# A change to a kernel

A Trainium2 kernel in raw Bass. Each change is traced through the code before it is run; then its result is given, and at the end why.

## The inputs

From the reference program:

~~~python
D_MODEL = 1024
BATCH = 1
SEQ = 512
DEPTH = 1
SSM_HEADS = 16
SSM_HEAD_DIM = 64
SSM_D_INNER = SSM_HEADS * SSM_HEAD_DIM
SSM_GROUPS = 2
SSM_STATE = 128
SSM_CONV_DIM = SSM_D_INNER + 2 * SSM_GROUPS * SSM_STATE
GDN_HEADS = 8
GDN_HEAD_K = 128
GDN_HEAD_V = 128
GDN_K_DIM = GDN_HEADS * GDN_HEAD_K
GDN_V_DIM = GDN_HEADS * GDN_HEAD_V
GDN_QKV_DIM = 2 * GDN_K_DIM + GDN_V_DIM
CONV_K = 4
CHUNK = 64
FFN_HIDDEN = -(-8 * D_MODEL // (3 * 256)) * 256
EPS = 1e-6
IN_SPLIT_SIZES = (SSM_D_INNER, SSM_CONV_DIM, SSM_HEADS,
                  GDN_QKV_DIM, GDN_V_DIM, GDN_HEADS, GDN_HEADS,
                  D_MODEL, D_MODEL)
IN_DIM = sum(IN_SPLIT_SIZES)
IN_SPLIT_IDX = tuple(int(i) for i in np.cumsum(IN_SPLIT_SIZES)[:-1])
_first_inputs = first_inputs
_narrow_inputs = first_inputs
HEAD_DIM = 64
RWKV_HEADS = 8
D_RWKV = RWKV_HEADS * HEAD_DIM
DECAY_LORA = 64
ICLR_LORA = 64
DECAY_SCALE = 0.606531
GN_EPS = 64e-5
ATT_HEADS = 8
D_ATT = ATT_HEADS * HEAD_DIM
def setup_inputs(seed=0):
    out = dict(first_inputs(seed))
    for name, value in second_inputs(seed + 1).items():
        if name != "x":
            out[name + "_2"] = value
    for name, value in third_inputs(seed + 2).items():
        if name != "x":
            out[name + "_3"] = value
    return out
def setup_inputs(seed=0):
    import zlib
    import numpy as np
    out = dict(_drawn_inputs(seed))
    spreads = {}
    factors = {'ssm_d': 3.338,
     'norm_w_2': 2.877,
     'w0_2': 3.382,
     'w_up_2': 3.684,
     'a0_2': 3.372,
     'a_up_2': 7.892,
     'k_k_2': 7.904,
     'r_k_2': 3.453,
     'gn_w_2': 6.388,
     'gn_b_2': 6.539,
     'q_gain_2': 8.0,
     'k_gain_2': 8.0,
     'w_b_out_2': 2.73,
     'ffn1_norm_3': 3.192,
     'mix_norm_3': 3.055,
     'a_ln_gain_3': 8.0,
     'a_ln_bias_3': 8.0,
     'a_b_s_3': 3.826,
     'b_q_norm_3': 6.55,
     'b_k_norm_3': 7.897,
     'b_lambda_q1_3': 64.0,
     'b_lambda_q2_3': 200.0,
     'b_lambda_k2_3': 8.0,
     'b_subln_3': 13.289,
     'ffn2_norm_3': 3.156}
    for name, (base, spread) in spreads.items():
        noise = np.random.default_rng([zlib.crc32(name.encode()), seed]).standard_normal(out[name].shape)
        drawn = base * np.exp(spread * noise) if base else spread * noise
        out[name] = __import__('jax').numpy.asarray(drawn.astype(out[name].dtype))
    for name, factor in factors.items():
        out[name] = (out[name] * factor).astype(out[name].dtype)
    return out
~~~

## The kernel

This version passes the check below. Parts that the changes do not touch are left out, as marked.

~~~python
import itertools
import math
from collections import namedtuple
import numpy as np
import concourse.bass as bass
from concourse import mybir
from contextlib import ExitStack
F32 = mybir.dt.float32
F32R = mybir.dt.float32r
I32 = mybir.dt.int32
ALU = mybir.AluOpType
ACT = mybir.ActivationFunctionType
AX = mybir.AxisListType
MUL, ADD, SUB, MAX, MIN = ALU.mult, ALU.add, ALU.subtract, ALU.max, ALU.min
# ... lines 15 to 49 left out
    at, n = {}, 0
    for k, v in c.items():
        at[k] = (n, n + v.shape[1])
# ... lines 53 to 77 left out
class Signal:
    def __init__(self, sem):
        self.sem, self.n, self.when, self.table = sem, 0, {}, None
    def begin(self):
        self.table, self.when, self.n = self.when if self.when else None, {}, 0
    def up(self, *event):
        self.n += 1
        if event:
            self.when[event] = self.n
        return self.sem, 1
    def now(self):
        return self.sem, self.n
    def at(self, *event):
        if self.table is None:
            return self.sem, 0
        return self.sem, self.table[event]
class Stage:
    def __init__(self, make, name):
        self.pe, self.dve, self.act, self.pool = (Signal(make(f"{name}_{e}")) for e in ("pe", "dve", "act", "pool"))
    def begin(self):
# ... lines 98 to 102 left out
    def wait_ge(self, sem, value):
        if value > self.had.get(id(sem), 0):
            self.had[id(sem)] = value
            if self.eng is not None:
                self.eng.wait_ge(sem, value)
# ... lines 108 to 117 left out
def v3(ap):
# ... lines 119 to 126 left out
SQ = (69, 70, 71)
FS = (60, 61, 62, 63)
FT, RB = (66, 67), 68
# ... lines 130 to 132 left out
K_CUM, K_TM, K_LAST, K_END, K_ECUM = 16, 17, 18, 19, 20
XS = tuple(range(21, 33))
XD = tuple(range(33, 41))
# ... lines 136 to 141 stand in the diff
AGAIN = (4, 5)
GG = (37, 38, 39, 40, 63, 64, 65, 66)
QKV = ((46, 47, 48), (49, 50, 52), (59, 60, 61))
XORD = (8, 9, 10, 11, 0, 1, 2, 3, 4, 5, 6, 7)
WD, UPW = 16, 17
MASK = (18, 19, 20, 21)
IQ, IK, IX_RL, IX_X = (22, 23, 24, 25), 26, (27, 28), 29
# ... lines 149 to 162 left out
NB = (7, 7, 7, 6, 7, 7, 7)
# ... lines 164 to 174 left out
for p in range(4):
    b, xyz = (RS0, RS1)[p % 2], ((2, 3, 4), (5, 6, 7))[p % 2]
    RP[p] = Duo(*xyz, f"gw{p % 2}", r=b, k=b + 1, v=b + 2, lw=b + 3, a=b + 4, c=b + 5, kk=b + 6, m=b + 7, W=b + 8,
                 sq=b + 16, mat=((b + 9, b + 9, b + 3, b + 5), (b + 10, b + 10, b + 8, b + 16)),
# ... lines 179 to 201 left out
PAIR = {
# ... lines 203 to 218 left out
CONV = {
# ... lines 220 to 227 left out
SEG = {k: [[(x[0], float(x[1:])) for x in part.split("|")] for part in v.split()] for k, v in dict(
    dense="p1.36", sums="p.32 v2.0 s.69", xd="p.43 v.68", bt="p.43 s.6", cb="p.86 v.68", st0="v1.7", st="p.86 v1.14",
    ch="p.23 v.68", che="s2.1", cm="v.75|g1.3", sz="s.6 v.69", sy="p1.6 v1.6", sn1="s.63", sn1p="p.25", sn2="v2.7", sn2p="p.45", sn3="v.74",
    pair="s.63 v.75", hq="p.86", hqs="s1.2", hn="v6.9", hnp="p.43", hn2="s.6", hg="p.23 v1.38 s1.23", hb="p.23 v1.5",
    hu="p1.72 v1.38", i0="g1.3|p.43 s.6 v1.5", il="p.55 s.6", ix="p.43 v.69", iu="p.43 s.6", ip="p.55 v.69", it="p.43 s.6", iq="g1.28", im="p.55 v.69",
    in_="p.55 v.65", hk="p.5 v2.0", hs1="p.22 v.35", hs2="p.22 s.28", hs3="p.54 v.33", ho="s.36", hon="v4.0",
    hos="p.43", ho2="v.74", hz="s.6 v.69", conv="s.72 v2.24", conv2="s.63 v.75", gate="s.6", branch="v.7", part="v1.4", sh="s.69 v.74", wd="s.63",
    ru="p1.2 s1.37", r1="v2.3 s.63", r1p="p.2", r2="v2.6", r2p="p1.72", r3="v2.3", r3p="p.86", r3b="v1.38", r4="v4.4|s1.9",
    rm="p1.1 v1.38", rt="p.43 s.6", rz="g1.05", s1="p.43 s.27", s2="p.22 v.29", s4="p.43 v1.0", s3="p.54", ry1a="s.6",
    ry1="p.86 v.69", ry2a="s.62", ry2="p.2", ry2n="v2.6", ry3p="p1.72", ry3="v3.0", rg="s.63", ixp="s.6", ixw="p.05 v.2",
# ... lines 238 to 243 stand in the diff
OPENERS = ("ixw", "ixs", "gvt", "gs")
IN_SIGHT, FIRST = 12, 40.0
def tiles(name, j, *after):
    return [("dense", name, j, c) for c in range(-(-WTS[name][1] // CH))] + list(after)
# ... lines 248 to 253 stand in the diff
    "st0": lambda g, c: [("xd", 4 * g + 3), ("sums", 4)] + [("st", g, c - 1) if c else ("cb", g)],
    "st": lambda g, c: [("st0", g, c)] + ([("sy", 3)] if g else []),
    "ch": lambda F, hh: [("sums", 4)] + ([("che", F - 1, hh)] if F else []) + ([("sy", F - 2)] if F >= 2 else []),
# ... lines 257 to 290 left out
    "an1": lambda *u: [("an0",) + u], "an2": lambda *u: [("an1",) + u], "an2p": lambda *u: [("an2",) + u, ("av",) + u],
    "an3": lambda *u: [("an2p",) + u], "frq": lambda h: [("an1", "f", h)], "fr": lambda h: [("an3", "f", h)],
# ... lines 293 to 299 stand in the diff
}
def other(kind, n, v):
# ... lines 302 to 313 left out
def after(s, last):
    out = AFTER[s[0]](*s[1:]) if s[0] in AFTER else [last] if last else []
    if s[0] == "sa" and s[2] == "d" and s[1]:
# ... lines 317 to 322 stand in the diff
        return [("hs3", j, 3)]
    if name == "pa" and j >= 13:
# ... lines 325 to 341 left out
    if name == "b_proj":
        return [("pair", "ydiff", h) for h in range(6)]
    if name == "a_proj":
        return [("pair", "yg", f) for f in range(4)]
    if name == "in3" and 16 <= j < 20:
        return [("gn2", 3)] + ([("pair", "yg", j - 18)] if j >= 18 else [])
# ... lines 348 to 354 stand in the diff
        for s in f:
            dense[-1].append([s]) if s[0] == "dense" and s[3] == 0 else dense[-1][-1].append(s)
    units = [[u if isinstance(u, list) else [u] for u in c] for c in chains]
    every = {s for f in fills for s in f} | {s for c in units for u in c for s in u}
    wants, evacuates = {}, {}
    for c in units:
        before = None
# ... lines 362 to 379 left out
    def length(s):
        if s not in tail:
            tail[s] = 0.0
            tail[s] = sum(max(x[1] for x in part) + 0.15 for part in SEG[s[0]]) + max((length(x) for x in gives[s]), default=0.0)
# ... lines 384 to 390 stand in the diff
    bound, pieces, pending = None, [], [list(f) for f in dense]
    count = [0]
# ... lines 393 to 505 left out
    out.sort()
    return [(e, s) for _, _, e, s in out]
# ... lines 508 to 514 stand in the diff
def inversion(v, levels):
    out = [("i0",) + v]
    for lev in range(3):
# ... lines 518 to 551 left out
def norm(n, head=()):
    first = [("nsum", 2, 7), ("nsum", 3, 7), ("rms2",)] if n == 3 else [("nsum", n, 7), ("rms", n)]
    return first + [("rmsp", n)] + list(head) + [("h", n, k) for k in range(9)]
# ... lines 555 to 564 left out
def ffn(f, down, n, ada=False):
    out = []
    g, g0, u, u0, m = FFN[f]
    done = 0
    for j in range(NFF):
        if j == 0:
            one, two = tiles(g, g0) + [("nsum", m, 7), ("rms", m)], tiles(u, u0) + [("rmsp", m), ("rb", m), ("ffg", f, 0), ("ffs", f, 0)]
        else:
            one, two = tiles(g, g0 + j, ("ffg", f, j)), [("ffs", f, j)] + tiles(u, u0 + j)
# ... lines 574 to 591 left out
def followed(name, gname, g0, x, m, tag):
    out = []
    for j in range(8):
        out += tiles(name, j, ("branch", name, j, gname, g0 + j, x[j], m[j])) + [("pair", tag, j - 2)] * (j > 1)
    return out + [("pair", tag, 6), ("pair", tag, 7)]
def attention_in(u):
# ... lines 598 to 608 stand in the diff
            after = [(k, F + 1, hh) for k in ("ch", "che") for hh in range(2)] if F % 4 < 3 else []
            out += ([(k, F, hh) for k in ("ch", "che") for hh in range(2)] if F % 4 == 0 else []) + [("cm", F, 0), ("cm", F, 1), tiles("s_z", F, ("sz", F))]
            out += after + [("sy", F)] + ([("xd", F + 4)] if g == 0 else [])
        return out
    def normed(g):
        out = []
        for f in range(4):
            out += [("sn1", g, f), ("sn1p", g, f)]
        return (out + [("sn2", g), ("sn2p", g)] + [("sn3", 4 * g + f) for f in range(4)]
                + [("pair", "yssm", 4 * g + f) for f in range(4)])
    chain = [tiles("small", 0)] + [("sums", n) for n in range(5)]
    for g in range(2):
        chain += [("bt", g), ("cb", g)] + ([("xd", f) for f in range(4)] if g == 0 else [])
# ... lines 622 to 628 stand in the diff
    heads = [[s for h in range(a, 8, 2) for s in gdn_head(h)] for a in range(2)]
    O += weave(heads + [[("pair", "ygdn", h) for h in range(4)]], sum([convs("qkv", range(3 * h, 3 * h + 3)) for h in range(2, 8)], []), rest)
    O += [("pair", "ygdn2", h) for h in range(4)]
    O += wide(followed("p_gdn2", "gate_g", 0, GG, M1, "m1") + residual("w_out", 1))
    O += ffn(0, "ff_dn", 2, True)
# ... lines 634 to 644 left out
    first = pa(1, 5, 9) + tiles("ik", 0, ("ixp", "ik", 0)) + [s for j in range(4) for s in tiles("iq", j, ("ixp", "iq", j))]
# ... lines 646 to 675 left out
def order_of_panels(steps):
    panel = [panel_of(s[1], s[2], CH * s[3]) for e, s in steps if "p" in e and first_of_panel(s)]
    out, loads, done, n = [], [], 0, 0
# ... lines 679 to 696 left out
    bank, before, had, pool, n = {}, {}, {}, (0, 1), 0
# ... lines 698 to 722 left out
ON_PE = [s for e, s in ORDER if "p" in e]
TURN = turns(ON_PE)
BANK, BEFORE = banks(ON_PE)
# ... lines 726 to 729 left out
def build(nc, D, out):
    with ExitStack() as stack:
# ... lines 732 to 735 left out
        CN, PC, X = sbuf("CN", [128, NCN]), sbuf("PC", [128, NPC]), sbuf("X", [128, 8, 512])
# ... lines 737 to 740 left out
        sbuf("tiles", [128, NT * 512])
        tile = [nc.alloc_sbuf_tensor_at(f"t{i}", [128, 512], F32, offset=base + 2048 * i)[:, :] for i in range(NT)]
        rounded = [nc.alloc_sbuf_tensor_at(f"u{i}", [128, 512], F32R, offset=base + 2048 * i)[:, :] for i in range(NT)]
        bank = [stack.enter_context(nc.psum_tensor(f"bank{i}", [128, 512], F32))[:, :] for i in range(8)]
        small, n = {}, 0
# ... lines 746 to 750 left out
        def t(i):
            return tile[i]
        def r(i):
            return rounded[i]
# ... lines 755 to 763 left out
        def kcols(i):
            return t(i)[:, 0:256].rearrange("p (t c) -> p t c", t=4)
# ... lines 766 to 768 left out
        s_l = {k: semaphore(f"s_load_{k}") for k in ("up", "gmlp", "diff")}
# ... lines 770 to 785 left out
        def x_ready(n, k):
            if n == 0:
                return s_x[k // 2], 16
            return RS.dve.at("got", {1: "w_out", 2: "ff_dn", 3: "ff_dn", 4: "w_o", 5: "f1d", 6: "out3"}[n], k)
        def x_before(name, j):
            return ()
        def gain(n, k):
            if n == 3:
                return small["gc"][:, k:k + 1]
            return P({0: "norm_mix_w", 1: "norm_ffn_w", 4: "ffn1_norm", 5: "mix_norm", 6: "ffn2_norm"}[n], k)
# ... lines 796 to 843 left out
        def att_room(u):
            h = u[1]
            if u[0] == "d":
                if h < 2:
                    return [RW.dve.at("y", h + 2), PR.dve.at("lo", "yr", h + 2)]
                return [PN.pe.at("dense", "a_out", 7), RW.dve.at("y", 2), RW.dve.at("y", 3)]
            return [DF.dve.at("y", h - 4)] if h >= 4 else [GM.dve.at("y", 3)] if h >= 2 else []
        def att_slot(u):
            h = u[1]
            if u[0] == "d":
# ... lines 854 to 860 stand in the diff
                    return r(2 * k), r(2 * k + 1)
                tag = TAG[name]
                w.wait_ge(*PR.dve.at("lo", tag, k))
                return r(PAIR[tag][1][k]), r(PAIR[tag][2][k])
            def dense(name, j, c):
                KT, cols = WTS[name][1:]
                b = bank[BANK[name, j]]
                if c == 0 and BEFORE[name, j] is not None:
                    w.wait_ge(*free(*BEFORE[name, j]))
                for k in range(CH * c, min(CH * c + CH, KT)):
                    key = panel_of(name, j, k)
# ... lines 872 to 878 stand in the diff
                    e.matmul(b[0:cols, :], wh, lo, start=False, stop=False)
                    i = e.matmul(b[0:cols, :], wl, hi, start=False, stop=(k == KT - 1))
                    if k % 8 == 7 or k == KT - 1:
                        i.then_inc(*PN.pe.up("used", key))
# ... lines 883 to 919 left out
            def nsum(n, k):
                w.wait_ge(s_c, 16)
                if k == 6:
                    w.wait_ge(*NM.dve.at("acc", n, 6))
                    token_sum(bank[NB[n]], t(SA[n][0]), 1, True, False).then_inc(*NM.pe.up("sum", n, 6))
                else:
                    w.wait_ge(*NM.act.at("sq", n, 7))
                    token_sum(bank[NB[n]], t(SA[n][2]), 1, False, True).then_inc(*NM.pe.up("sum", n, 7))
            def rmsp(n):
                w.wait_ge(*NM.dve.at("y", n))
                if n == 3:
                    p_ = parts["gw0"]
                    spread(bank[NB[3]], p_[:, 4:8], p_[:, 12:16]).then_inc(*NM.pe.up("r", 3))
                    spread(bank[NB[2]], p_[:, 0:4], p_[:, 8:12]).then_inc(*NM.pe.up("r", 2))
                else:
                    spread(bank[NB[n]], parts["nw"][:, 0:4], parts["nw"][:, 4:8]).then_inc(*NM.pe.up("r", n))
            def scaled(n):
                w.wait_ge(*NM.dve.at("xs", 7))
            def sums(n):
                raw, tm = t(SUMS[0]), t(K_TM)
# ... lines 940 to 959 left out
            def bt(g):
# ... lines 961 to 1142 left out
            def ixs(qb, h):
                W_ = 128 * (qb + 1)
# ... lines 1145 to 1279 left out
            def sa(qb, *u):
                q = AS[u]
                W_ = 128 * (qb + 1)
# ... lines 1283 to 1345 left out
            do = dict(dense=dense, nsum=nsum, rmsp=rmsp, scaled=scaled, sums=sums, xd=xd, bt=bt, cb=cb, st=st, ch=ch, sy=sy,
# ... lines 1347 to 1353 left out
        def vector(e, w):
# ... lines 1355 to 1374 left out
            def newton_parts(g, x, xc, y, v, hi, lo, part=None, limit=None):
# ... lines 1376 to 1398 left out
                e.scalar_tensor_tensor(out=hi, in0=v, scalar=1.5, in1=xc, op0=ADD, op1=MUL).then_inc(*g.up())
                e.scalar_tensor_tensor(out=y, in0=v, scalar=1.5, in1=xc, op0=ADD, op1=MUL).then_inc(*g.up())
                w.wait_ge(*g.now())
                e.tensor_tensor(lo, y, hi.bitcast(F32), SUB).then_inc(*g.up())
            def acc(n, k):
                w.wait_ge(*NM.act.at("sq", n, k))
                if k >= 2:
                    w.wait_ge(*NM.dve.at("acc", n, k - 1))
                s = t(SA[n][0])
                e.tensor_tensor(s, s, t(SA[n][1 + k % 2]), ADD).then_inc(*NM.dve.up("acc", n, k))
            def rms2():
                q = small["gw0"]
                hi, lo = parts["gw0"][:, 0:8], parts["gw0"][:, 8:16]
                w.wait_ge(*NM.pe.at("sum", 2, 7))
                e.tensor_scalar(q[:, 0:4], bank[NB[2]][:, 0:4], 1.0 / 1024, 1e-6, MUL, ADD).then_inc(*NM.dve.up())
# ... lines 1414 to 1421 left out
            def rms(n):
                q = small["nw"]
                w.wait_ge(*NM.pe.at("sum", n, 7))
                e.tensor_scalar(q[:, 0:4], bank[NB[n]][:, 0:4], 1.0 / 1024, 1e-6, MUL, ADD).then_inc(*NM.dve.up())
                newton_parts(NM.dve, q[:, 0:4], q[:, 4:8], q[:, 8:12], q[:, 12:16], parts["nw"][:, 0:4], parts["nw"][:, 4:8])
# ... lines 1427 to 1439 stand in the diff
                    if n == 3:
                        e.scalar_tensor_tensor(out=r(2 * k - 1), in0=t(SQ[(k - 1) % 3]), scalar=small["mod"][:, k - 1:k],
                                               in1=r(2 * k - 2).bitcast(F32), op0=ADD, op1=SUB).then_inc(*NM.dve.up("lo", n, k - 1))
# ... lines 1443 to 1448 stand in the diff
                                       op1=SUB).then_inc(*NM.dve.up("lo", n, k))
            def xscale(n, k):
                w.wait_ge(*NM.pe.at("r", n))
                e.scalar_tensor_tensor(out=X[:, k, :], in0=X[:, k, :], scalar=P("final_norm_w", k), in1=bank[NB[n]], op0=MUL,
                                       op1=MUL).then_inc(*NM.dve.up("xs", k))
            def pair(tag, k):
                src, hi, lo = PAIR[tag]
                w.wait_ge(*PR.act.at("hi", tag, k))
                e.tensor_tensor(r(lo[k]), t(src[k]), r(hi[k]).bitcast(F32), SUB).then_inc(*PR.dve.up("lo", tag, k))
            def ffg(f, j):
                name, j0 = FFN[f][0], FFN[f][1]
                w.wait_ge(*PN.pe.at("dense", name, j0 + j))
                w.wait_ge(*NM.act.at("rb", FFN[f][4]))
                if j >= 4:
                    w.wait_ge(*PR.dve.at("lo", f"hid{f}", j - 4))
                e.tensor_tensor(t(FS[j % 4]), bank[BANK[name, j0 + j]], t(RB), MUL).then_inc(*FF.dve.up("got", name, j0 + j))
            def ffs(f, j):
# ... lines 1466 to 1469 left out
                e.scalar_tensor_tensor(out=s, in0=s, scalar=0.5, in1=bank[NB[FFN[f][4]]], op0=MUL, op1=MUL).then_inc(*FF.dve.up("sr", f, j))
            def ffu(f, j):
                name, j0 = FFN[f][2], FFN[f][3]
                s = t(FS[j % 4])
                w.wait_ge(*PN.pe.at("dense", name, j0 + j))
                w.wait_ge(*FF.dve.at("sr", f, j))
                e.tensor_tensor(s, s, bank[BANK[name, j0 + j]], MUL).then_inc(*FF.dve.up("got", name, j0 + j))
            def res(name, j):
                scale = small["hm"][:, j:j + 1] if name == "w_o" else None if name == "ff_dn" else 0.5
                b = bank[BANK[name, j]]
                w.wait_ge(*PN.pe.at("dense", name, j))
# ... lines 1481 to 1487 left out
            def conv(which, j):
                wname, nt = CONV[which][0], CONV[which][2]
                name, gj = CONV[which][3](j)
                b, c = bank[BANK[name, gj]], t(CT[j % 2])
                w.wait_ge(*CV.act.at("c0", which, j))
                for s in (1, 2, 3):
                    if s > 1:
                        w.wait_ge(*CV.dve.now())
                    e.scalar_tensor_tensor(out=c[:, s:512], in0=b[:, 0:512 - s], scalar=half(wname, (3 - s) * nt + gj),
                                           in1=c[:, s:512], op0=MUL, op1=ADD).then_inc(*CV.dve.up())
                CV.dve.when["got", name, gj] = CV.dve.when["c", which, j] = CV.dve.n
            def conv2(which, j):
                o = t(CONV[which][1][j])
                w.wait_ge(*CV.act.at("t", which, j))
                e.scalar_tensor_tensor(out=o, in0=o, scalar=1.0, in1=t(CT[j % 2]), op0=ADD,
                                       op1=MUL).then_inc(*CV.dve.up("out", which, j))
            def sums(n):
                tm, end = kcols(K_TM), kcols(K_END)
                z, u, ex, sp = (v24(t(SUMS[1])[:, 96 * i:96 * i + 96]) for i in range(4))
                a, eq = (v24(t(SUMS[2])[:, 128 * i:128 * i + 96]) for i in (0, 1))
                def after(i, *name):
                    i.then_inc(*SU.dve.up(*name))
# ... lines 1510 to 1518 stand in the diff
                                    ADD).then_inc(*SU.dve.up("beta"))
                if n == 2:
                    w.wait_ge(*SU.act.at("e"))
                    after(e.tensor_scalar(u, ex, 1.0, None, ADD), "u1")
# ... lines 1523 to 1535 left out
                if n == 3:
# ... lines 1537 to 1540 left out
                    e.tensor_tensor(end[:, :, 0:24], v24(bank[6][:, 0:96]), tm[:, :, 0:24], SUB).then_inc(*SU.dve.up("end"))
# ... lines 1542 to 1553 left out
            def st0(g, c):
# ... lines 1555 to 1559 left out
                for f in range(4):
                    end = kcols(K_END)[:, c, 8 * g + 2 * f:8 * g + 2 * f + 2].unsqueeze(2)
                    e.tensor_tensor(xe[:, f * 128:f * 128 + 128].rearrange("p (h i) -> p h i", h=2),
                                    v3(t(XD[4 * g + f]))[:, c, :].rearrange("p (h i) -> p h i", h=2),
                                    end.broadcast_to([128, 2, 64]), MUL).then_inc(*SS.dve.up("xe", g, c))
# ... lines 1565 to 1786 left out
            def ada0():
# ... lines 1788 to 1821 left out
            def halves():
# ... lines 1823 to 1833 left out
            def ixs(qb, h):
                W_ = 128 * (qb + 1)
                n = IXN(qb, h)
                acc, rl = t(MASK[qb])[:, 0:W_], t(IX_RL[n % 2])[:, 0:W_]
# ... lines 1838 to 1841 left out
                    e.tensor_scalar(acc, rl, wt, None, MUL).then_inc(*IX.dve.up("acc", n))
                else:
                    w.wait_ge(*IX.dve.at("acc", n - 1))
                    e.scalar_tensor_tensor(out=acc, in0=rl, scalar=wt, in1=acc, op0=MUL, op1=ADD).then_inc(*IX.dve.up("acc", n))
            def ixt(qb, r0, r1):
                W_ = 128 * (qb + 1)
                acc = t(MASK[qb])[:, 0:W_]
# ... lines 1849 to 1984 left out
            def sa(qb, *u):
                q = AS[u]
                W_ = 128 * (qb + 1)
# ... lines 1988 to 1997 left out
            def sb(m, qb, *u):
                q = AS[u]
                W_ = 128 * (qb + 1)
# ... lines 2001 to 2066 left out
            def rope(n):
# ... lines 2068 to 2072 left out
                def after(i, *name):
                    i.then_inc(*DF.dve.up(*name))
                    w.wait_ge(*DF.dve.now())
# ... lines 2076 to 2088 left out
            def lam():
# ... lines 2090 to 2097 left out
                e.tensor_tensor(c[:, 2:3], c[:, 1:2], c[:, 0:1], SUB).then_inc(*DF.dve.up())
                w.wait_ge(*DF.dve.now())
                e.tensor_scalar(c[:, 2:3], c[:, 2:3], LAM_INIT, None, SUB).then_inc(*DF.dve.up("lam"))
            def rotg():
                w.wait_ge(*PN.pe.at("dense", "f1d", 7))
# ... lines 2103 to 2148 left out
            def fc4(h):
                q = AS["f", h]
                o = t(YD[h])
# ... lines 2152 to 2158 stand in the diff
                      ixw=ixw, ixs=ixs, ixt=ixt, sh=sh, r1=r1, r2=r2, r3=r3, r3b=r3b, r4=r4, rm=rm, s2=s2, s4=s4, ry1=ry1,
                      ry2n=ry2n, ry3=ry3, an2=an2, sa=sa, sb=sb, dg=dg, do_=do_, gw=gw, gn=gn, gnn=gnn, gn2=gn2, gs=gs,
                      rope=rope, lam=lam, rotg=rotg, frq=frq, fr=fr, ft1=ft1, ft2=ft2, ft3=ft3, fc2=fc2, fc4=fc4)
# ... lines 2162 to 2164 left out
        def scalar(e, w):
            def split(q):
# ... lines 2167 to 2170 left out
                if q >= NH:
                    w.wait_ge(*PN.pe.at("used", RPANELS[q - NH]))
                e.activation(R[q % NH][:, 0:n], W[p % NW][:, 0:n], ACT.Copy).then_inc(*PN.act.up("hi", key))
            def sq(n, k):
                w.wait_ge(*x_ready(n, k))
                if k >= 3:
# ... lines 2177 to 2182 stand in the diff
                    if n == 3:
                        e.activation(r(2 * k), t(SQ[k % 3]), ACT.Identity,
                                     bias=small["mod"][:, k:k + 1]).then_inc(*NM.act.up("hi", n, k))
                    else:
                        e.activation(r(2 * k), t(SQ[k % 3]), ACT.Copy).then_inc(*NM.act.up("hi", n, k))
            def rb(n):
                w.wait_ge(*NM.pe.at("r", n))
                e.activation(t(RB), bank[NB[n]], ACT.Copy).then_inc(*NM.act.up("rb", n))
            def xg(n, k):
                w.wait_ge(*x_ready(n, k))
                e.activation(r(2 * k), X[:, k, :], ACT.Copy, scale=gain(n, k)).then_inc(*NM.act.up("hi", n, k))
            def pair(tag, k):
                src, hi, lo = PAIR[tag]
                for x in ready(tag, k):
                    w.wait_ge(*x)
                e.activation(r(hi[k]), t(src[k]), ACT.Copy).then_inc(*PR.act.up("hi", tag, k))
            def ffg(f, j):
# ... lines 2200 to 2202 left out
                    w.wait_ge(*FF.dve.at("s", f, j - 2))
                e.activation(t(FT[j % 2]), t(FS[j % 4]), ACT.Tanh, scale=0.5).then_inc(*FF.act.up("t", f, j))
            def conv(which, j):
# ... lines 2206 to 2211 stand in the diff
                e.activation(t(CT[j % 2]), bank[BANK[name, gj]], ACT.Identity, scale=half(wname, 3 * nt + gj),
                             bias=half("ssm_conv_b", j) if which == "xbc" else 0.0).then_inc(*CV.act.up("c0", which, j))
            def conv2(which, j):
                w.wait_ge(*CV.dve.at("c", which, j))
                for x in conv_room(which, j):
                    w.wait_ge(*x)
                e.activation(t(CONV[which][1][j]), t(CT[j % 2]), ACT.Tanh).then_inc(*CV.act.up("t", which, j))
            def sums(n):
                tm, lst, end, ecum = (kcols(i) for i in (K_TM, K_LAST, K_END, K_ECUM))
                z, u, ex, sp = (v24(t(SUMS[1])[:, 96 * i:96 * i + 96]) for i in range(4))
                if n == 0:
                    w.wait_ge(s_p, 16)
                    e.activation(small["al"], PC[:, PAT["alog"][0]:PAT["alog"][1]], ACT.Exp).then_inc(*SU.act.up("al"))
                    w.wait_ge(*PN.pe.at("dense", "small", 0))
                    e.activation(t(SUMS[0])[0:64], bank[BANK["small", 0]][0:64], ACT.Copy).then_inc(*SU.act.up("raw"))
                    SU.act.when["got", "small", 0] = SU.act.n
# ... lines 2228 to 2234 stand in the diff
                    e.activation(ex, u, ACT.Exp).then_inc(*SU.act.up("e"))
                    w.wait_ge(*SU.dve.at("u1"))
                    e.activation(sp, u, ACT.Ln).then_inc(*SU.act.up("ln"))
                if n == 4:
# ... lines 2239 to 2242 left out
                    e.activation(t(K_END)[:, 256:512], t(K_TM)[:, 0:256], ACT.Copy, scale=-1.0).then_inc(*SU.act.up("ntm"))
            def bt(g):
                w.wait_ge(*SS.pe.at("bt", g))
                if g:
                    w.wait_ge(*SS.pe.at("st", 0, 2))
                e.activation(t(S_BT), bank[5], ACT.Copy).then_inc(*SS.act.up("bt", g))
# ... lines 2249 to 2261 left out
            def sz(F):
                w.wait_ge(*PN.pe.at("dense", "s_z", F))
                if F:
                    w.wait_ge(*SS.dve.at("y", F - 1))
                e.activation(t(S_Z), bank[BANK["s_z", F]], ACT.Tanh, scale=0.5).then_inc(*SS.act.up("z", F))
            def sn1(g, f):
                w.wait_ge(*SS.dve.at("y", 4 * g + f))
                e.activation(t(YP[0][4 * g + f]), t(XS[4 * g + f]), ACT.Square).then_inc(*SS.act.up("sq", g, f))
            def i0(*v):
                V_ = INV[v]
                w.wait_ge(*IV.pe.at("L", v))
                e.activation(t(V_.L), bank[V_.by], ACT.Copy).then_inc(*IV.act.up("L", v))
            def il(lev, *v):
                V_ = INV[v]
                w.wait_ge(*IV.pe.at("sq", v, lev))
                e.activation(t(V_.e), bank[V_.bx], ACT.Copy).then_inc(*IV.act.up("e", v, lev))
            def it(*v):
                V_ = INV[v]
                w.wait_ge(*IV.pe.at("pt", v))
                e.activation(t(V_.U), bank[V_.bx], ACT.Copy).then_inc(*IV.act.up("pt", v))
            def iu(n, *v):
                V_ = INV[v]
                w.wait_ge(*IV.pe.at("u", v, n))
                e.activation(t(V_.U), bank[V_.by], ACT.Copy).then_inc(*IV.act.up("u", v, n))
# ... lines 2286 to 2321 left out
            def ada0():
# ... lines 2323 to 2332 left out
            def ixs(qb, h):
                W_ = 128 * (qb + 1)
# ... lines 2335 to 2338 left out
                e.activation(t(IX_RL[n % 2])[:, 0:W_], bank[BANK["ixs", qb * 8 + h]][:, 0:W_], ACT.Relu,
                             scale=0.125).then_inc(*IX.act.up("got", "ixs", qb * 8 + h))
# ... lines 2341 to 2418 left out
            def an3(*u):
# ... lines 2420 to 2422 left out
                e.activation(t(q.k), bank[q.X], ACT.Identity, bias=0.0,
                             scale=small["qk"] if u[0] == "d" else P(q.gains[1])).then_inc(*AT.act.up("kn", u))
            def sa(qb, *u):
                q = AS[u]
                W_ = 128 * (qb + 1)
# ... lines 2428 to 2432 left out
            def sc(m, qb, *u):
                q = AS[u]
                W_ = 128 * (qb + 1)
# ... lines 2436 to 2438 left out
                e.activation(t(q.et[m])[:, 0:W_], bank[(q.X, q.Y)[m]][:, 0:W_], ACT.Copy).then_inc(*AT.act.up("et", u, m, qb))
            def dg(f):
                q = AS["d", f]
                w.wait_ge(*PN.pe.at("dense", "gb", f))
                for x in att_slot(("d", f)):
                    w.wait_ge(*x)
                if f >= 2:
                    w.wait_ge(*PR.dve.at("lo", "yd", f - 2))
                e.activation(t(q.o), bank[BANK["gb", f]], ACT.Tanh, scale=0.5).then_inc(*AT.act.up("gb", f))
            def gv(j):
                w.wait_ge(*PN.pe.at("dense", "in3", 20 + j))
                if j >= 3:
                    w.wait_ge(*GM.pe.at("vt", j - 3))
                e.activation(t(G_T[j % 3]), bank[BANK["in3", 20 + j]], ACT.Gelu).then_inc(*GM.act.up("got", "in3", 20 + j))
# ... lines 2453 to 2466 left out
            def gu(f):
                w.wait_ge(*PN.pe.at("dense", "in3", 16 + f))
                if f >= 2:
                    w.wait_ge(*PR.dve.at("lo", "yg", f - 2))
                w.wait_ge(*GM.act.at("var", 3))
                e.activation(t(G_T[f % 2]), bank[BANK["in3", 16 + f]], ACT.Gelu).then_inc(*GM.act.up("got", "in3", 16 + f))
# ... lines 2473 to 2480 left out
            def ft1(h):
                q = AS["f", h]
                w.wait_ge(*AT.pe.at("pv", ("f", h), 3))
                e.activation(t(YD[h]), bank[q.Z], ACT.Copy).then_inc(*DF.act.up("o", h))
            def ft1s(h):
                q = AS["f", h]
                w.wait_ge(*DF.dve.at("oc", h))
                e.activation(t(q.e[0]), t(q.e[0]), ACT.Square, scale=2.0 ** -32).then_inc(*DF.act.up("sq", h))
            def ft2r(h):
# ... lines 2490 to 2496 stand in the diff
                      gu=gu, rope=rope, lam=lam, ft1=ft1, ft1s=ft1s, ft2r=ft2r)
            for on, (kind, *a) in ORDER:
                if "s" in on and kind in do:
                    do[kind](*a)
        def gpsimd(e, w):
            def split(q):
# ... lines 2503 to 2505 left out
                w.wait_ge(*PN.act.at("hi", key))
# ... lines 2507 to 2509 left out
                i.then_inc(*PN.pool.up("lo", key))
            def h(n, k):
                if n != 3 and k and k % 2 == 0:
                    w.wait_ge(*NM.act.at("hi", n, k - 1))
                    e.tensor_tensor(r(2 * k - 1), t(SQ[(k - 1) % 3]), r(2 * k - 2).bitcast(F32),
                                    SUB).then_inc(*NM.pool.up("lo", n, k - 1))
            def cm(F, hh):
                c_ = t(S_CH[F % 2][hh][1])
                w.wait_ge(*SS.act.at("c", F, hh))
                w.wait_ge(*CV.dve.at("out", "xbc", 10 + F // 4))
# ... lines 2520 to 2527 left out
            def iq(n, *v):
                V_ = INV[v]
                w.wait_ge(*(IV.pe.at("y", v, n - 1) if n else IV.pe.at("sq", v, 2)))
# ... lines 2531 to 2547 left out
            do = dict(split=split, h=h, cm=cm, i0=i0, iq=iq, branch=branch, mask0=mask0, rz=rz)
# ... lines 2549 to 2551 left out
        def sync(e, w):
            sent = [0]
            def fetch(upto):
                while sent[0] < min(upto, len(PANELS)):
                    p = sent[0]
                    name, j, k0, k1 = PANELS[p]
                    if p >= NW:
                        before = PANELS[p - NW]
                        if before[0] == "ada":
                            w.wait_ge(*AD.dve.at("read", before[1]))
                        else:
                            w.wait_ge(*PN.pool.at("lo", before))
                    n = (k1 - k0) * WTS[name][2]
                    e.dma_start(W[p % NW][:, 0:n], D[name][j // GROUP.get(name, 1), :, k0:k1, :].rearrange("p k n -> p (k n)")).then_inc(s_w[p % NW], 16)
                    sent[0] += 1
            def split(q):
                fetch(PLACE[RPANELS[q]] + NW)
            def ada(j):
                fetch(PLACE["ada", j, 0, 8] + NW)
            def begin():
# ... lines 2572 to 2577 stand in the diff
            def store(j):
                w.wait_ge(*RS.dve.at("got", "f2d", j))
                e.dma_start(out[:, j, :], X[:, j, :]).then_inc(s_o, 16)
# ... lines 2581 to 2595 left out
            do = dict(split=split, ada=ada, begin=begin, store=store, load=load)
# ... lines 2597 to 2629 left out
def layout(I):
# ... lines 2631 to 2666 left out
    up = np.zeros((128, 2, 512), np.float32)
# ... lines 2668 to 2672 left out
    dtb, alog = (np.broadcast_to(np.concatenate([I[f"ssm_{k}"][0], I[f"gdn_{k}"][0]])[None], (128, 24))
                 for k in ("dt_bias", "a_log"))
    two = np.tile
    P = {
# ... lines 2677 to 2704 left out
~~~

## The check

Each version is built for the chip and then run in the instruction-level simulator with its race detector on. The run must end, and the outputs must be finite and agree with the reference within bounds. A version can fail by a data race, a semaphore race, a deadlock, NaN or inf, wrong values, a read of memory that it has not written, or a refusal by the build. The simulator fills memory that was never written with NaN and refuses most reads of bytes that still belong to an earlier tile.

## Change 1, to the kernel above

~~~diff
--- before.py
+++ after.py
@@ -136,6 +136,8 @@
 SUMS = (41, 42, 43, 44)
 S_BT, S_CB, S_ST, S_XE, S_Z = 41, 42, (43, 44, 45), 51, 61
 S_CH = tuple(tuple((53 + 4 * a + 2 * b, 54 + 4 * a + 2 * b) for b in range(2)) for a in range(2))
+UX = (tuple(range(21, 29)), tuple(range(33, 41)))
+RAW = (("small", 0), ("s_xbc", 8), ("s_xbc", 9), ("s_xbc", 10))
 YP = (tuple(range(33, 41)), tuple(range(63, 71)))
 M1 = tuple(range(21, 29))
 YG = tuple(range(29, 37))
@@ -238,6 +240,7 @@
     ixs="p.64 s.5 v.6", ixt="v1.2", ax="s.6", ap="s.6", av="p.43 s.6", an0="p.86", an1="s1.18", an2="v5.2", an2p="p.43",
     an3="s.68", sa="p1.1 v1.37 s1.48", sb="v1.0", sc="p.27 s.43", sd="p.72", dg="s.6 v.69", do_="v.69", frq="p.86 v2.3", fr="p.86 v2.4",
     ft1="s.6 v.45", ft1s="s.63", ft1p="p.86", ft2="v4.1", ft2r="s.63", ft3="v1.5", fc1="p.2", fc2="v3.6", fc3="p.45", fc4="v.74", gv="s.6", gu="s.6", gvt="p.43 s1.13",
+    nsum="p.9", rms="v3.4", rmsp="p.45", rb="s.63", h="v1.05 s.63 g.65", cr="v.75",
     gn="v1.5 s.73", gnn="v5.7", gn2="v1.5", gs="p1.72 v1.5").items()}
 EVACUATE = ("conv", "sz", "hz", "gate", "branch", "part", "sh", "ax", "ap", "dg", "gv", "gu", "ixp", "ixw", "ixs", "gvt", "gs")
 IDLE_ONLY = ("ixt",)
@@ -248,6 +251,9 @@
 def opens(name, j):
     return ("dense", name, j, -(-WTS[name][1] // CH) - 1)
 AFTER = {
+    "nsum": lambda n, k: [("nsum", 0, 6)] if k == 7 else [], "rms": lambda n: [("nsum", 0, 7)], "rmsp": lambda n: [("rms", 0)],
+    "h": lambda n, k: [("h", 0, k - 1) if k else ("rb", 0)], "rb": lambda n: [("rmsp", 0)], "cr": lambda j: [("rb", 0)],
+    "sums": lambda n: [("sums", n - 1) if n else opens("small", 0)] + [("rmsp", 0)] * (n == 1),
     "xd": lambda f: [("conv2", "xbc", f)] + [("cb", 0) if f == 0 else ("st", 0, 2) if f == 4 else ("xd", f - 1)],
     "bt": lambda g: [("conv2", "xbc", 8 + g), ("xd", 7) if g else ("sums", 3)],
     "cb": lambda g: [("conv2", "xbc", 10 + g), ("bt", g)] + ([("cm", 3, 1)] if g else []),
@@ -293,7 +299,7 @@
     "sa": lambda qb, *u: [("sc", m, qb - 1) + u for m in range(2 if u[0] == "d" else 1)] if qb else [("an3",) + u] + [("fr", u[1]), ("frq", u[1])] * (u[0] == "f"),
     "sb": lambda m, qb, *u: [("sa", qb) + u],
     "sc": lambda m, qb, *u: [("sb", m, qb) + u], "sd": lambda qb, *u: [("sc", m, qb) + u for m in range(2 if u[0] == "d" else 1)],
-    "conv": lambda which, j: [("conv2",) + CONV[which][4](j)] if CONV[which][4](j) else [],
+    "conv": lambda which, j: ([("conv2",) + CONV[which][4](j)] if CONV[which][4](j) else []) + [("cr", j)] * (CONV[which][3](j) in RAW),
     "conv2": lambda which, j: [("conv", which, j)], "branch": lambda name, j, gname, gj, x, m: [("gate", gname, gj, x)],
     "part": lambda name, j, gname, gj, x, m: [("gate", gname, gj, x)],
     "do_": lambda f: [("dg", f), ("sd", 3, "d", f)], "ft1": lambda h: [("sd", 3, "f", h)],
@@ -317,6 +323,8 @@
         out = out + [("ixt", s[1], 15, 16)]
     return out
 def room(name, j):
+    if (name, j) == ("s_xbc", 11):
+        return [("h", 0, 3)]
     if name == "s_z":
         return [("sy", j - 1)] if j else []
     if name == "g_z":
@@ -348,7 +356,7 @@
     if name == "in3" and j >= 24:
         return [("ft3", j % 8 - 4)] if j % 8 >= 4 else [("pair", "yg", 3)] if j % 8 >= 2 else []
     return []
-def weave(chains, *fills):
+def weave(chains, *fills, begun_at=(0.0, 0.0, 0.0)):
     dense, chain, sight = [], {}, []
     for f in fills:
         dense.append([])
@@ -384,7 +392,7 @@
         return tail[s]
     for s in every:
         length(s)
-    now, out = dict(p=0.0, v=0.0, s=0.0, g=0.0), []
+    now, out = dict(p=0.0, v=begun_at[0], s=begun_at[1], g=begun_at[2]), []
     end, begun, jobs = {}, set(), dict(p=[], v=[], s=[], g=[])
     left = {}
     freed, opened = {}, [0]
@@ -508,7 +516,7 @@
 def convs(which, js):
     out = []
     for n, j in enumerate(js):
-        out += tiles(*CONV[which][3](j), ("conv", which, j))
+        out += tiles(*CONV[which][3](j), *([("cr", j)] if CONV[which][3](j) in RAW else []), ("conv", which, j))
         if n:
             out.append(("conv2", which, js[n - 1]))
     return out + [("conv2", which, js[-1])]
@@ -598,11 +606,15 @@
     q = AS[u]
     return (tiles(q.name, q.jv, ("ax",) + u) + tiles(q.name, q.jq, ("ap", 0) + u) + tiles(q.name, q.jk, ("ap", 1) + u))
 def order():
-    O = [("begin",), ("ada0",), ("halves",)]
-    for k in range(8):
-        O += [("sq", 0, k)] + ([("acc", 0, k)] if 1 <= k <= 6 else [])
-    O += [("nsum", 0, 6), ("splits", 3)]
-    O += norm(0)
+    O = [("begin",), ("ada0",), ("halves",), ("splits", 1)]
+    done = 0
+    for k in range(0, 8, 2):
+        O += [("xu", k), ("xu", k + 1)] + [("splits", 2)] * (k == 0)
+        for i in range(done, k if k < 6 else 8):
+            O += [("sq", 0, i)] + ([("acc", 0, i)] if 1 <= i <= 6 else [])
+        done = k
+    O += [("splits", 3)]
+    first = [("nsum", 0, 6), ("nsum", 0, 7), ("rms", 0), ("rmsp", 0), ("rb", 0)] + [("h", 0, k) for k in range(9)]
     def channel(g):
         out = []
         for F in range(4 * g, 4 * g + 4):
@@ -622,7 +634,7 @@
         for c in range(3):
             chain += [("st0", g, c), ("st", g, c)]
         chain += channel(g)
-    O += weave([chain, normed(0) + normed(1)], convs("xbc", XORD) + convs("qkv", range(6)))
+    O += weave([first, chain, normed(0) + normed(1)], convs("xbc", XORD) + convs("qkv", range(6)), begun_at=(8.0, 8.0, 4.0))
     rest = gated("p_ssm", "gate_s", 0, M1)
     rest += [s for j in range(8) for s in tiles("gate_g", j, ("gate", "gate_g", j, GG[j]))]
     rest += [s for j in range(8) for s in tiles("p_gdn", j, ("part", "p_gdn", j, "gate_g", j, GG[j], M1[j]))]
@@ -854,7 +866,10 @@
                 return [AT.dve.at("y", "d", h - 2)] if h >= 2 else [RW.dve.at("y", h + 2)]
             return [DF.dve.at("y", h - 2)] if h >= 2 else []
         def tensor(e, w):
-            def operand(name, k):
+            def operand(name, j, k):
+                if (name, j) in RAW:
+                    w.wait_ge(*NM.dve.at("xlo", k))
+                    return r(UX[0][k]), r(UX[1][k])
                 if name in NORM_OF:
                     n = NORM_OF[name]
                     w.wait_ge(*(NM.pool if k % 2 and n in (0, 5) else NM.dve).at("lo", n, k))
@@ -872,7 +887,7 @@
                     m = (key[3] - key[2]) * cols
                     half_ = R[RPLACE[key] % NH]
                     at = (j % GROUP.get(name, 1) * KT + k % 8) * cols
-                    hi, lo = operand(name, k)
+                    hi, lo = operand(name, j, k)
                     w.wait_ge(*PN.pool.at("lo", key))
                     wh, wl = half_[:, at:at + cols], half_[:, 1024 + at:1024 + at + cols]
                     e.matmul(b[0:cols, :], wh, hi, start=(k == 0), stop=False)
@@ -1427,13 +1442,13 @@
                 NM.dve.when["y", n] = NM.dve.n
             def h(n, k):
                 if k < 8:
-                    w.wait_ge(*NM.pe.at("r", n))
+                    w.wait_ge(*(NM.pe.at("r", n) if n else NM.act.at("rb", 0)))
                     if n == 3:
                         w.wait_ge(*AD.dve.at("mod"))
                     if k >= 3:
                         w.wait_ge(*NM.act.at("hi", n, k - 3))
                         w.wait_ge(*(NM.dve if k % 2 or n == 3 else NM.pool).at("lo", n, k - 3))
-                    e.scalar_tensor_tensor(out=t(SQ[k % 3]), in0=X[:, k, :], scalar=gain(n, k), in1=bank[NB[n]], op0=MUL,
+                    e.scalar_tensor_tensor(out=t(SQ[k % 3]), in0=X[:, k, :], scalar=gain(n, k), in1=bank[NB[n]] if n else t(RB), op0=MUL,
                                            op1=MUL).then_inc(*NM.dve.up("h", n, k))
                 if k and (k % 2 or n == 3):
                     w.wait_ge(*NM.act.at("hi", n, k - 1))
@@ -1443,6 +1458,15 @@
                     else:
                         e.tensor_tensor(r(2 * k - 1), t(SQ[(k - 1) % 3]), r(2 * k - 2).bitcast(F32),
                                         SUB).then_inc(*NM.dve.up("lo", n, k - 1))
+            def xu(k):
+                w.wait_ge(*NM.act.at("xhi", k))
+                e.scalar_tensor_tensor(out=r(UX[1][k]), in0=X[:, k, :], scalar=gain(0, k), in1=r(UX[0][k]).bitcast(F32), op0=MUL,
+                                       op1=SUB).then_inc(*NM.dve.up("xlo", k))
+            def cr(j):
+                b = bank[BANK["s_xbc", j]]
+                w.wait_ge(*PN.pe.at("dense", "s_xbc", j))
+                w.wait_ge(*NM.act.at("rb", 0))
+                e.tensor_tensor(b, b, t(RB), MUL).then_inc(*CV.dve.up("root", j))
             def xg(n, k):
                 w.wait_ge(*NM.act.at("hi", n, k))
                 e.scalar_tensor_tensor(out=r(2 * k + 1), in0=X[:, k, :], scalar=gain(n, k), in1=r(2 * k).bitcast(F32), op0=MUL,
@@ -1510,9 +1534,13 @@
                     w.wait_ge(*SU.dve.now())
                 if n == 1:
                     dtb = PC[:, PAT["dtb"][0]:PAT["dtb"][1]].unsqueeze(1).broadcast_to([128, 4, 24])
+                    raw = kcols(SUMS[3])
                     e.memset(t(K_TM)[:, 0:256], 0.0).then_inc(*SU.dve.up())
                     w.wait_ge(*SU.pe.at("tr"))
-                    after(e.tensor_tensor(z, bank[4][:, 0:256].rearrange("p (t c) -> p t c", t=4)[:, :, 0:24], dtb, ADD), "z")
+                    w.wait_ge(*NM.dve.at("y", 0))
+                    after(e.tensor_tensor(raw, bank[4][:, 0:256].rearrange("p (t c) -> p t c", t=4),
+                                          small["nw"][:, 8:12].unsqueeze(2).broadcast_to([128, 4, 64]), MUL), "scaled")
+                    after(e.tensor_tensor(z, raw[:, :, 0:24], dtb, ADD), "z")
                     after(e.scalar_tensor_tensor(out=u, in0=z, scalar=-1.0, in1=z, op0=MUL, op1=MIN), "u")
                     w.wait_ge(*SU.act.at("beta"))
                     e.tensor_scalar(tm[:, :, 32:40], t(SUMS[2])[:, 96:128].rearrange("p (t c) -> p t c", t=4), 0.5, 0.5, MUL,
@@ -2152,7 +2180,7 @@
                 w.wait_ge(*DF.pe.at("rb", h))
                 w.wait_ge(*DF.act.at("o", h))
                 e.scalar_tensor_tensor(out=o, in0=o, scalar=P("subln"), in1=bank[q.X], op0=MUL, op1=MUL).then_inc(*DF.dve.up("y", h))
-            do = dict(acc=acc, rms2=rms2, rms=rms, h=h, xg=xg, xscale=xscale, pair=pair, ffg=ffg, ffs=ffs, ffu=ffu, res=res,
+            do = dict(acc=acc, xu=xu, cr=cr, rms2=rms2, rms=rms, h=h, xg=xg, xscale=xscale, pair=pair, ffg=ffg, ffs=ffs, ffu=ffu, res=res,
                       conv=conv, conv2=conv2, sums=sums, xd=xd, st0=st0, st=st, ch=ch, cb=cb, cm=cm, sz=sz, sy=sy, sn2=sn2,
                       sn3=sn3, i0=i0, ix=ix, ip=ip, im=im, in_=in_, hn=hn, hg=hg, hb=hb, hu=hu, hk=hk, hs1=hs1, hs3=hs3,
                       hon=hon, ho2=ho2, hz=hz, part=part, branch=branch, ada0=ada0, ada=ada, ada3=ada3, halves=halves,
@@ -2177,6 +2205,9 @@
                     w.wait_ge(*NM.dve.at("acc", n, k - 2))
                 e.activation(t(SA[n][1 + k % 2 if k else 0]), X[:, k, :], ACT.Square,
                              scale=P("final_norm_w", k) if n == 3 else 1.0).then_inc(*NM.act.up("sq", n, k))
+            def xu(k):
+                w.wait_ge(*x_ready(0, k))
+                e.activation(r(UX[0][k]), X[:, k, :], ACT.Copy, scale=gain(0, k)).then_inc(*NM.act.up("xhi", k))
             def h(n, k):
                 if k < 8:
                     w.wait_ge(*NM.dve.at("h", n, k))
@@ -2206,6 +2237,8 @@
                 wname, nt = CONV[which][0], CONV[which][2]
                 name, gj = CONV[which][3](j)
                 w.wait_ge(*PN.pe.at("dense", name, gj))
+                if (name, gj) in RAW:
+                    w.wait_ge(*CV.dve.at("root", gj))
                 w.wait_ge(*HF.dve.at("half"))
                 if CONV[which][4](j):
                     w.wait_ge(*CV.dve.at("out", *CONV[which][4](j)))
@@ -2228,7 +2261,7 @@
                 if n == 1:
                     w.wait_ge(*SU.dve.at("z"))
                     e.activation(t(SUMS[2])[:, 96:128].rearrange("p (t c) -> p t c", t=4),
-                                 bank[4][:, 0:256].rearrange("p (t c) -> p t c", t=4)[:, :, 32:40], ACT.Tanh,
+                                 kcols(SUMS[3])[:, :, 32:40], ACT.Tanh,
                                  scale=0.5).then_inc(*SU.act.up("beta"))
                 if n == 2:
                     w.wait_ge(*SU.dve.at("u"))
@@ -2490,7 +2523,7 @@
                 q = AS["f", h]
                 w.wait_ge(*DF.dve.at("rec", h))
                 e.activation(t(q.q), t(q.q), ACT.Sqrt, scale=(1.0 - LAM_INIT) ** 2 * 2.0 ** -64).then_inc(*DF.act.up("r", h))
-            do = dict(split=split, sq=sq, h=h, rb=rb, xg=xg, pair=pair, ffg=ffg, conv=conv, conv2=conv2, sums=sums, bt=bt,
+            do = dict(split=split, sq=sq, xu=xu, h=h, rb=rb, xg=xg, pair=pair, ffg=ffg, conv=conv, conv2=conv2, sums=sums, bt=bt,
                       che=che, sz=sz, sn1=sn1, i0=i0, il=il, it=it, iu=iu, hqs=hqs, hn2=hn2, hg=hg, hs2=hs2, ho=ho, hz=hz,
                       gate=gate, ada0=ada0, ixp=ixp, ixs=ixs, sh=sh, wd=wd, ru=ru, r1=r1, r4=r4, rt=rt, s1=s1, ry1a=ry1a,
                       ry2a=ry2a, rg=rg, ax=ax, av=av, ap=ap, an1=an1, an3=an3, sa=sa, sc=sc, dg=dg, gv=gv, gvt=gvt, gn=gn,
@@ -2572,6 +2605,7 @@
                 e.dma_start(PC[:, :], D["params"]).then_inc(s_p, 16)
                 e.dma_start(CN[:, 0:256], D["consts"][:, 0:256]).then_inc(s_c, 16)
                 for i in range(4):
+                    fetch(min(i + 1, 2))
                     e.dma_start(X[:, 2 * i:2 * i + 2, :], D["x"][:, 2 * i:2 * i + 2, :]).then_inc(s_x[i], 16)
                 fetch(NW)
                 e.dma_start(CN[:, 256:NCN], D["consts"][:, 256:NCN]).then_inc(s_c2, 16)
~~~

### Trace

1. Hunks in order.
 - New names: UX = tiles 21..28 (hi) and 33..40 (lo). RAW = small 0 and s_xbc 8, 9, 10.
 - SEG gains costs for nsum, rms, rmsp, rb, h and cr. AFTER gains edges for them and for sums and conv.
 - `room` for s_xbc 11 now returns `("h", 0, 3)`. `weave` takes `begun_at`. `convs` inserts `cr`.
 - `order` issues splits 1, 2 and 3 around `xu`, `sq` and `acc`. It moves norm 0 into a chain `first` inside the weave.
 - `operand` takes j and returns UX for RAW.
 - `h` for n = 0 waits on `rb` and reads tile 68 instead of bank 7.
 - New DVE `xu` and `cr`, and new ACT `xu`. DVE sums(1) scales bank 4 into tile 44, and ACT beta reads tile 44.
 - ACT conv waits for "root". Sync `begin` interleaves `fetch` with the X loads.

2. Algebra. The norm root is one number per token, so (x*gain)W times the root equals W applied to the normed x. For s_xbc 8..10, `cr` multiplies `bank[BANK["s_xbc", j]]` by `t(RB)`, the root spread over all partitions, before the convolution. For small, the transposed bank 4 is [128 tokens, 4, 64] and is multiplied by `small["nw"][:, 8:12]`. `newton_parts` gets q[:, 8:12] as y, and y receives the final 1.5+v product. `w.wait_ge(*NM.dve.at("y", 0))` covers it. The bias `dtb` is added after scaling. The values hold.

3. Operand legality. `cr` reads one PSUM tensor and one SBUF tensor and writes fp32 PSUM in place, which the PSUM page allows. sums(1) reads bank 4 and a broadcast SBUF scalar view, one PSUM input. `xu` writes F32R tiles from ACT and DVE, as `xg` does. These are legal.

4. `cr` against its neighbours. It waits on PE "dense" and ACT "rb". ACT conv waits `CV.dve.at("root", gj)`. DVE conv waits on "c0", hence after root. No other engine touches the bank until conv's "got". The increments go through `up`, and `now()` includes them.

5. Are UX tiles overwritten too early? XS = 21..32, so conv2 of j = 8..11 presumably lands in 29..32, and j = 0 in 21. XORD puts 0 after 11. conv(0) needs PE "dense" of s_xbc 0, which follows the RAW groups s_xbc 8..10 in XORD, and matmuls complete in program order. If small is also earlier, tile 21 is free by then. XD(0) = 33 needs conv2 xbc 0 too. For small, the chain starts with it; its exact place is in left-out code. `yp` squares come later still.

6. Does ACT `xu` read params that have landed? It waits only for `x_ready(0, k)`, which is s_x, while `gain(0, k)` reads PC. `ada0` and `halves` precede it, but ACT's ada0 is left out (2323 to 2332). ACT sums(0) has its own `w.wait_ge(s_p, 16)`. Whether ACT already held s_p before xu(0) is not shown, so this stays an open possibility. DVE `xu` follows `halves`, which has to read params.

7. Bank 7. The DVE reads of `bank[NB[0]]` became reads of tile 68, and ACT rb reads bank 7. Convs of RAW and hence bt and cb depend on cr and so on rb. h(0, k) reads RB; the next rb is rb(1), much later. Tile 44 is read by ACT beta, and DVE waits for "beta" afterwards. Later uses of tile 44 (S_ST) come after sums.

8. Sync: `fetch(min(i + 1, 2))` sends panels 0 and 1, both below NW unless NW < 2, so no wait is met. Splits 1, 2, 3 read as rising limits; their expansion is left out.

9. Engine order around s_xbc 11, the first dense using h tiles. `operand("s_xbc", 11, k)` waits for "lo" of norm 0 for k = 0..7. lo(7) is made by h(0, 8) on DVE, after `NM.act.at("hi", 0, 7)` by ACT h(0, 7). Formerly `O += norm(0)` put every h before the weave. Now the weave only knows `room("s_xbc", 11)` = h(0, 3), so it may place the group once h(0, 3) is done, and its end need not follow h(0, 8).

10. Can conv(11) precede h(0, 7) on ACT? ACT conv(11) waits `PN.pe.at("dense", "s_xbc", 11)`. If it stands before ACT h(0, 7), then the dense waits for lo(7), lo(7) waits for hi(7), and hi(7) is queued behind conv(11): a cycle. The only edge that `AFTER` gives conv(11) is conv2 of xbc 9; it names no h. So nothing printed forbids this placement.

11. Times by the scheduler's numbers. A dense chunk is p1.36. That fits two k values of three 512-column matmuls, so 8 k take about 5.4 in four chunks. h is "v1.05 s.63 g.65", 2.33 plus gaps, and AFTER chains h(0, k) to h(0, k-1). DVE starts at 8.0: rms ends near 11.4, rmsp near 12, rb near 12.7. With no contention h(0, 3) ends near 23, and h(0, 7)'s ACT part falls near 32.

12. The PE side: small and s_xbc 8 fill the two pool banks by about 11, and 9 follows after sums(0) frees one. 10 needs conv(8), which needs cr after 12.7, so its bank frees near 17.5 and 10 ends near 23. s_xbc 11 then runs about 23 to 28.5, and conv(11) is ready near 29, earlier than h(0, 7) near 32. DVE work of cr and conv delays the h steps further, and h(0, 4..8) gives little to successors, so its tail length is small. Step 9's gap is therefore likely reached. The weave's exact placement rule (lines 393 to 505) is left out; if a successor may start before the predecessor's last segment, h would take about 1.05 each and could just keep pace.

13. Weighing. Data flow, legality and values hold where shown. The strongest fault is the partial room edge `("h", 0, 3)`: conv(11) can be queued in front of the h steps that its own matmul needs, and the strict in-order ACT and DVE queues then never move. The missing s_p wait of ACT xu is second and rests on unseen lines. The forecast is a deadlock, with real doubt because the scheduler body is hidden.

Verdict before the run: it deadlocks (chance of passing: 50 in 100).

### Result

The version deadlocked.

~~~text
DeadlockException: Deadlock detected!
simulate(): machine quiescent with 38 timeline(s) still parked — deadlock:
  core 0 I-16355: parked on SemWait { wait: SyncWait { sync_type: semaphore, id: 124, ant_name: Some("conv_act"), wait_mode: sem_ge_imm, wait_value: Some(6), wait_reg: None }, receive_overhead_ns: 7 }
  core 0 I-22643: parked on SemWait { wait: SyncWait { sync_type: semaphore, id: 114, ant_name: Some("panel_pe"), wait_mode: sem_ge_imm, wait_value: Some(5), wait_reg: None }, receive_overhead_ns: 4 }
  core 0 I-26120: parked on SemWait { wait: SyncWait { sync_type: semaphore, id: 116, ant_name: Some("panel_act"), wait_mode: sem_ge_imm, wait_value: Some(9), wait_reg: None }, receive_overhead_ns: 35 }
[cut]
~~~

## Trying a fix

Step 10 found it: conv_act 6 is c0 of conv(11), panel_pe 5 likely s_xbc 11 behind small, 8, 9, 10; panel_act 9 is a Pool split queued behind. The room edge must name h(0, 8), the step that makes lo(7), so the dense and its conv follow every h.

~~~diff
--- before.py
+++ after.py
@@ -325,5 +325,5 @@
 def room(name, j):
     if (name, j) == ("s_xbc", 11):
-        return [("h", 0, 3)]
+        return [("h", 0, 8)]
     if name == "s_z":
         return [("sy", j - 1)] if j else []
~~~

With h(0, 8) as the room edge, the weave should place s_xbc 11, and so conv(11), after all hi and lo steps of norm 0 on ACT, DVE and Pool. The h chain needs nothing from s_xbc 11, so no cycle in the edges is added. The risks are the left-out placement of splits and banks, which shifts with the order, and the s_p wait of ACT xu, which this patch leaves alone. A pass is more likely than not. Chance of passing: 77 in 100.

The patched version passed the check.

The pass confirms that the order built with `return [("h", 0, 8)]` runs to its end in the simulator; the patched version was not run on a chip. It does not show which events the counts 6, 5 and 9 name: that reading rests on left-out lines and on the placement by the left-out scheduler lines. The patch cures the fault and keeps the raw groups. It gives up the overlap of early s_xbc 11 matmuls with h(0, 4) to h(0, 8). An edge to h(0, 8) in the "conv" entry of `AFTER` alone was not tried, and other steps that wait on later PE work could still be placed ahead of the h steps.

## Why change 1 failed

The rule comes from the code: `order` must place every producer of a group's operands before that group's evacuation on an in-order engine. Before the change, `O += norm(0)` preceded the weave and protected these waits. The same cycle would hang a chip, because the Trainium skill gives ScalarE and VectorE strict FIFO queues.

The trace in hindsight. The forecast was right. Steps 9 and 10 decided it.

Step 9 is false in "lo(7) is made by h(0, 8) on DVE": the DVE branch for n = 0 runs at odd k and writes even lo's. Pool's `k % 2 == 0` branch at k = 8 writes lo(7). Pool still waits for ACT "hi" 7, so the cycle stands.

Steps 11 and 12 estimated times without the scheduler body, and "fits two k values" guessed CH. Step 5 rested on left-out placement of small, step 8 on the unseen expansion of splits. Step 7's "The DVE reads of `bank[NB[0]]` became reads of tile 68" holds only for `h`: DVE `rms` still reads bank 7.

The result settles the placement doubt of step 12. Step 6's doubt about s_p on ACT `xu` did not bite: the patched version has the same `xu` and passed.

To carry over. When a norm moves from before a woven schedule into one of its chains, check that the ordering edge of the first matmul group reading its tiles names the last producing step, not an early one, because evacuations on in-order engines can be queued ahead of the rest.
